# Reordering the last expert-selection, transpose and gate-building steps at the end of the routing phase

A Trainium2 kernel in Tile, reviewed for correctness before it was run.

## The reference

~~~python
import jax, jax.numpy as jnp
from jax import lax
import numpy as np
D_MODEL = 1024
BATCH = 1
SEQ = 1024
DEPTH = 1
CHUNK = 64
D_MIX = D_MODEL
D_POOL = D_MIX // 2
POOL_WINDOWS = (2, 4, 8, 16)
N_POOL_GROUPS = len(POOL_WINDOWS)
POOL_GROUP = D_POOL // N_POOL_GROUPS
D_SGU = D_MIX - D_POOL
SGU_HEADS = 4
SGU_HEAD_DIM = D_SGU // SGU_HEADS
SGU_BLOCK = 128
D_IN = D_POOL + 2 * D_SGU
PEER_HEADS = 8
N_KEYS = 128
N_EXPERTS = N_KEYS * N_KEYS
PEER_TOPK = 16
D_QUERY = 256
D_HALF = D_QUERY // 2
PEER_TOKEN_BLOCK = 128
EPS = 1e-6
kernel_name = "hybrid_pool_sgu_peer_block"
def rmsnorm(x, g):
    xf = x.astype(jnp.float32)
    y = xf * lax.rsqrt(jnp.mean(xf * xf, axis=-1, keepdims=True) + EPS)
    return (y * g.astype(jnp.float32)).astype(x.dtype)
def layernorm(x, g):
    xf = x.astype(jnp.float32)
    mu = jnp.mean(xf, axis=-1, keepdims=True)
    var = jnp.mean(jnp.square(xf - mu), axis=-1, keepdims=True)
    return ((xf - mu) * lax.rsqrt(var + EPS) * g.astype(jnp.float32)).astype(x.dtype)
def pool_mixer(a, pool_w, pool_scale):
    B, S, _ = a.shape
    af = a.astype(jnp.float32).reshape(B, S, N_POOL_GROUPS, POOL_GROUP)
    cs = jnp.cumsum(af, axis=1)
    pos = jnp.arange(S, dtype=jnp.float32)[None, :, None]
    outs = []
    for g, w in enumerate(POOL_WINDOWS):
        csg = cs[:, :, g]
        lagged = jnp.pad(csg, ((0, 0), (w, 0), (0, 0)))[:, :S]
        count = jnp.minimum(pos + 1.0, float(w))
        outs.append((csg - lagged) / count - af[:, :, g])
    d = jnp.stack(outs, axis=2).astype(a.dtype)
    y = jnp.einsum('bsgc,gcd->bsgd', d, pool_w)
    return y.reshape(B, S, D_POOL) * pool_scale
def sgu_mixer(uv, sgu_norm_g, sgu_w, sgu_b):
    B, S, _ = uv.shape
    uv = jax.nn.gelu(uv)
    u, v = uv[..., :D_SGU], uv[..., D_SGU:]
    v = layernorm(v, sgu_norm_g)
    ch = jnp.arange(SGU_BLOCK) // CHUNK
    mask = ch[None, :] <= ch[:, None]
    ws = jnp.where(mask[None], sgu_w, jnp.zeros_like(sgu_w))
    vb = v.reshape(B, S // SGU_BLOCK, SGU_BLOCK, SGU_HEADS, SGU_HEAD_DIM)
    gate = jnp.einsum('hij,bnjhc->bnihc', ws, vb) + jnp.transpose(sgu_b)[None, None, :, :, None]
    return u * gate.reshape(B, S, D_SGU)
def peer_ffn(h, wq, keys, u_tab, v_tab):
    B, S, D = h.shape
    xt = h.reshape((B * S) // PEER_TOKEN_BLOCK, PEER_TOKEN_BLOCK, D)
    def block(xb):
        T = xb.shape[0]
        q = (xb @ wq).reshape(T, PEER_HEADS, 2, D_HALF)
        s = jnp.einsum('thpd,phkd->thpk', q, keys).astype(jnp.float32)
        s_top, i_top = lax.top_k(s, PEER_TOPK)
        cand_s = s_top[:, :, 0, :, None] + s_top[:, :, 1, None, :]
        cand_i = i_top[:, :, 0, :, None] * N_KEYS + i_top[:, :, 1, None, :]
        cand_s = cand_s.reshape(T, PEER_HEADS, PEER_TOPK * PEER_TOPK)
        cand_i = cand_i.reshape(T, PEER_HEADS, PEER_TOPK * PEER_TOPK)
        best_s, best_pos = lax.top_k(cand_s, PEER_TOPK)
        idx = jnp.take_along_axis(cand_i, best_pos, axis=-1)
        gate = jax.nn.softmax(best_s, axis=-1)
        u = u_tab[idx]
        v = v_tab[idx]
        act = jax.nn.gelu(jnp.einsum('td,thkd->thk', xb, u).astype(jnp.float32))
        return jnp.einsum('thk,thkd->td', (gate * act).astype(xb.dtype), v)
    return lax.map(block, xt).reshape(B, S, D)
def setup_inputs(seed: int = 0) -> dict:
    key = jax.random.key(seed)
    ks = jax.random.split(key, 16)
    f32 = jnp.float32
    L, D = DEPTH, D_MODEL
    x = jax.random.normal(ks[0], (BATCH, SEQ, D), f32)
    norm1_g = 1.0 + 0.02 * jax.random.normal(ks[1], (L, D), f32)
    w_in = jax.random.normal(ks[2], (L, D, D_IN), f32) * D ** -0.5
    pool_w = jax.random.normal(ks[3], (L, N_POOL_GROUPS, POOL_GROUP, POOL_GROUP), f32) * POOL_GROUP ** -0.5
    pool_scale = 1.0 + 0.02 * jax.random.normal(ks[4], (L, D_POOL), f32)
    sgu_norm_g = 1.0 + 0.02 * jax.random.normal(ks[5], (L, D_SGU), f32)
    sgu_w = jax.random.normal(ks[6], (L, SGU_HEADS, SGU_BLOCK, SGU_BLOCK), f32) * SGU_BLOCK ** -0.5
    sgu_b = 1.0 + 0.02 * jax.random.normal(ks[7], (L, SGU_HEADS, SGU_BLOCK), f32)
    w_out = jax.random.normal(ks[8], (L, D_MIX, D), f32) * D_MIX ** -0.5
    norm2_g = 1.0 + 0.02 * jax.random.normal(ks[9], (L, D), f32)
    peer_wq = jax.random.normal(ks[10], (L, D, PEER_HEADS * D_QUERY), f32) * D ** -0.5
    peer_keys = jax.random.normal(ks[11], (L, 2, PEER_HEADS, N_KEYS, D_HALF), f32) * D_HALF ** -0.5
    peer_u = jax.random.normal(ks[12], (L, N_EXPERTS, D), f32) * D ** -0.5
    peer_v = jax.random.normal(ks[13], (L, N_EXPERTS, D), f32) * PEER_HEADS ** -0.5
    final_g = 1.0 + 0.02 * jax.random.normal(ks[14], (D,), f32)
    return {"x": x, "norm1_g": norm1_g, "w_in": w_in, "pool_w": pool_w,
            "pool_scale": pool_scale, "sgu_norm_g": sgu_norm_g, "sgu_w": sgu_w,
            "sgu_b": sgu_b, "w_out": w_out, "norm2_g": norm2_g, "peer_wq": peer_wq,
            "peer_keys": peer_keys, "peer_u": peer_u, "peer_v": peer_v,
            "final_g": final_g}
def reference(x, norm1_g, w_in, pool_w, pool_scale, sgu_norm_g, sgu_w, sgu_b,
              w_out, norm2_g, peer_wq, peer_keys, peer_u, peer_v, final_g):
    h = x
    for l in range(DEPTH):
        z = rmsnorm(h, norm1_g[l]) @ w_in[l]
        a = pool_mixer(z[..., :D_POOL], pool_w[l], pool_scale[l])
        b = sgu_mixer(z[..., D_POOL:], sgu_norm_g[l], sgu_w[l], sgu_b[l])
        h = h + jnp.concatenate([a, b], axis=-1) @ w_out[l]
        h = h + peer_ffn(rmsnorm(h, norm2_g[l]), peer_wq[l], peer_keys[l], peer_u[l], peer_v[l])
    return rmsnorm(h, final_g)
_drawn_inputs = setup_inputs
def setup_inputs(seed=0):
    import zlib
    import numpy as np
    out = dict(_drawn_inputs(seed))
    spreads = {}
    factors = {'pool_scale': 11.663,
     'sgu_norm_g': 17.765,
     'sgu_b': 16.108,
     'norm2_g': 9.971,
     'final_g': 8.182}
    for name, (base, spread) in spreads.items():
        noise = np.random.default_rng([zlib.crc32(name.encode()), seed]).standard_normal(out[name].shape)
        drawn = base * np.exp(spread * noise) if base else spread * noise
        out[name] = __import__('jax').numpy.asarray(drawn.astype(out[name].dtype))
    for name, factor in factors.items():
        out[name] = (out[name] * factor).astype(out[name].dtype)
    return out
~~~

## The kernel before

This version deadlocked:

~~~text
DeadlockException: Deadlock detected!
Tile lists_7660 (needed by I-7661, InstTensorCopy from kernel.py::356) is waiting for a slot of tag 'lists' (without tag= or offset=, a tile's tag is its name) of pool 'tk' (bufs=1); all of that tag's slots are held by lists_7535.
Tile eq_7625 (needed by I-7626, InstTensorTensor from kernel.py::399) is waiting for a slot of tag 'eq' (without tag= or offset=, a tile's tag is its name) of pool 'tk' (bufs=1); all of that tag's slots are held by eq_7618.
Tile key0_7616 (needed by I-7624, InstTensorTensor from kernel.py::404) is waiting for a slot of tag 'key0' (without tag= or offset=, a tile's tag is its name) of pool 'tk' (bufs=2); all of that tag's slots are held by key0_7358, key0_7488.
Tile ab1_7733 (needed by I-7738, InstTensorScalarPtr from kernel.py::393) is waiting for a slot of tag 'ab1' (without tag= or offset=, a tile's tag is its name) of pool 'tk' (bufs=1); all of that tag's slots are held by ab1_7608.
Tile h_24944 (needed by I-24945, InstDMACopy from kernel.py::479) is waiting for a slot of tag 'h' (without tag= or offset=, a tile's tag is its name) of pool 'hp' (bufs=2); all of that tag's slots are held by h_22492, h_22514.
If the tiles on a line above must be live at the same time, raise bufs= for their tag or give some of them another tag.
  line 700, in kernel: with tile.TileContext(nc, schedule_with_timeline_sim=True) as tc:
~~~

~~~python
from contextlib import ExitStack
import concourse.bass as bass
import concourse.tile as tile
from concourse import mybir
from concourse.masks import make_identity
from concourse._compat import with_exitstack
F32 = mybir.dt.float32
F32R = mybir.dt.float32r
BF16 = mybir.dt.bfloat16
I32 = mybir.dt.int32
U32 = mybir.dt.uint32
AF = mybir.ActivationFunctionType
ALU = mybir.AluOpType
AX = mybir.AxisListType
P = 128
S = 1024
D = 1024
NDC = D // P
HALF = 512
DP = 512
DS = 512
NG = 4
WINDOWS = (2, 4, 8, 16)
PH = 8
NK = 128
TK = 16
NLIST = 2 * PH
EPS = 1e-6
NEG = -3.0e38
WC = 256
CHUNKS = ((0, False), (256, False), (512, True), (768, True))
N = 256
NB = N // P
ND = sum(N for _, dense in CHUNKS if dense)
DBLK = ND // P
D0 = S - ND
GROUP = 4
TB = 4
GT = 32
GI = 4
G1, G2, G3 = 2, 4, 24
SLOW, FEW = 128, 3
EARLY = (((0,), ()), ((), (0,)))
LATE = (((1,), ()), ((2,), (1,)), ((3,), (2,)), ((), (3,)))
RUNS = ((0, 1, 16), (1, 7, 8), (8, 8, 1))
NC = sum(na * nb for _, na, nb in RUNS)
@with_exitstack
def hybrid_block(ctx: ExitStack, tc: tile.TileContext, t: dict, out: bass.AP):
    nc = tc.nc
    ctx.enter_context(nc.allow_non_contiguous_dma(reason="small per-channel vectors"))
    const = ctx.enter_context(tc.tile_pool(name="const", bufs=1))
    rt = ctx.enter_context(tc.tile_pool(name="rt", bufs=S // N))
    hp = ctx.enter_context(tc.tile_pool(name="hp", bufs=2))
    gat = ctx.enter_context(tc.tile_pool(name="gat", bufs=5))
    sp = ctx.enter_context(tc.tile_pool(name="sp", bufs=2))
    dram = ctx.enter_context(tc.tile_pool(name="dram", bufs=1, space=bass.MemoryType.DRAM))
    ps = ctx.enter_context(tc.tile_pool(name="ps", bufs=4, space=bass.MemoryType.PSUM))
    ps1 = ctx.enter_context(tc.tile_pool(name="ps1", bufs=1, space=bass.MemoryType.PSUM))
    ident = const.tile([P, P], F32, name="ident")
    make_identity(nc, ident)
    iota_a = const.tile([P, TK, PH], BF16, name="iota_a")
    nc.gpsimd.iota(iota_a, pattern=[[1, TK], [0, PH]], base=0, channel_multiplier=0,
                   allow_small_or_imprecise_dtypes=True)
    iota_k = const.tile([P, NK], F32, name="iota_k")
    nc.gpsimd.iota(iota_k, pattern=[[1, NK]], base=0, channel_multiplier=0,
                   allow_small_or_imprecise_dtypes=True)
    inv = const.tile([P, NG, TK], F32, name="inv")
    for g, w in enumerate(WINDOWS):
        for s in range(TK):
            nc.gpsimd.memset(inv[:, g, s:s + 1], 1.0 / min(s + 1, w))
    wz = []
    for i in range(2):
        z = const.tile([P, 4, 63], F32, name=f"wz{i}")
        nc.gpsimd.memset(z, 0.0)
        wz.append(z)
    def rows(ap, n):
        return bass.AP(tensor=ap.tensor, offset=ap.offset, ap=[[0, P], [1, n]])
    def vec(name, n):
        v = const.tile([P, n], F32, name=name)
        nc.sync.dma_start(v, t[name])
        return v
    g1 = vec("norm1_g", NDC)
    psc = vec("pool_scale", NG)
    sg = vec("sgu_norm_g", NG)
    ptail = const.tile([P, NG, TK], F32, name="ptail")
    g2row = const.tile([P, D], F32, name="g2row")
    xdh = const.tile([P, NDC, ND], F32R, name="xdh")
    xdl = const.tile([P, NDC, ND], F32R, name="xdl")
    hS = dram.tile([S, D], F32, name="hS")
    G = dram.tile([NK // GI, ND // GT, P, GI, GT], F32, name="G")
    def rsqrt(pool, dst, ssum, scale, n):
        v = pool.tile([P, 8], F32, name="rs_v")[:, :n]
        a = pool.tile([P, 8], F32, name="rs_a")[:, :n]
        b = pool.tile([P, 8], I32, name="rs_b")[:, :n]
        nc.vector.tensor_scalar(v, ssum, -0.5 * scale, -0.5 * EPS, op0=ALU.mult, op1=ALU.add)
        nc.vector.tensor_single_scalar(b, v.bitcast(I32), 1, op=ALU.logical_shift_right)
        nc.vector.tensor_scalar(dst.bitcast(I32), b, -1.0, float(0x5F3759DF + 0x40000000 - 0x00400000),
                                op0=ALU.mult, op1=ALU.add)
        for _ in range(3):
            nc.vector.tensor_mul(a, dst, dst)
            nc.vector.tensor_mul(a, a, v)
            nc.vector.scalar_tensor_tensor(dst, a, 1.5, dst, op0=ALU.add, op1=ALU.mult)
    def f32(r):
        return r.bitcast(F32)
    def split(hi, lo, src, by=None):
        nc.scalar.activation(hi, src, AF.Copy)
        if by is not None:
            by.tensor_sub(lo, src, f32(hi))
        else:
            nc.vector.scalar_tensor_tensor(lo, src, 1.0, f32(hi), op0=ALU.mult, op1=ALU.subtract)
    def mm3(dst, lhs, rhs, first=True, last=True):
        n = len(lhs)
        for c in range(n):
            (lh, ll), (rh, rl) = lhs[c], rhs[c]
            nc.tensor.matmul(dst, lh, rh, start=first and c == 0, stop=False)
            nc.tensor.matmul(dst, lh, rl, start=False, stop=False)
            nc.tensor.matmul(dst, ll, rh, start=False, stop=last and c == n - 1)
    routed = {}
    r2s = {}
    found = {}
    r2d = {}
    picked = {}
    turned = {}
    later = []
    def flush():
        todo = list(later)
        later.clear()
        for f in todo:
            f()
    def project(fr, name, col, xs, by_token, by):
        his, los = [], []
        for half in range(2):
            raw = fr.tile([P, 4, WC], F32, name="w_raw", bufs=2)
            nc.sync.dma_start(raw, t[name][half * HALF:(half + 1) * HALF, col:col + WC]
                              .rearrange("(c p) e -> p c e", p=P))
            hi = fr.tile([P, 4, WC], F32R, name="w_hi", bufs=3)
            lo = fr.tile([P, 4, WC], F32R, name="w_lo", bufs=3)
            split(hi, lo, raw, by)
            his.append(hi)
            los.append(lo)
        res = []
        for x in xs:
            dst = ps.tile([P, 2, N], F32, name="mm")
            for i in range(2):
                part = slice(i * P, (i + 1) * P)
                lhs, rhs = [], []
                for c in range(NDC):
                    hi, lo = his[c // 4][:, c % 4, :], los[c // 4][:, c % 4, :]
                    if by_token:
                        lhs.append((x[0][:, c, part], x[1][:, c, part]))
                        rhs.append((hi, lo))
                    else:
                        lhs.append((hi[:, part], lo[:, part]))
                        rhs.append((x[0][:, c, :], x[1][:, c, :]))
                mm3(dst[:, i, :], lhs, rhs)
            res.append(dst)
        flush()
        return res
    class Chunk:
        def __init__(self, fc, fr, tk, t0):
            self.fc, self.fr, self.tk, self.t0 = fc, fr, tk, t0
            o = t0 % ND
            self.a = xdh[:, :, o:o + N], xdl[:, :, o:o + N]
        def tmp(self, cols):
            return self.fr.tile([P, 2 * (TK + N)], F32, name="tmp", bufs=4)[:, :cols]
        def project(self, name, col, x, by_token):
            return project(self.fr, name, col, [x], by_token, nc.gpsimd if self.t0 else None)
        def mix(self):
            fc, fr, t0 = self.fc, self.fr, self.t0
            xh = fc.tile([P, NDC, N], F32R, name="xh")
            xl = fc.tile([P, NDC, N], F32R, name="xl")
            for c in range(0, NDC, 2):
                raw = self.tmp(2 * N).rearrange("p (c s) -> p c s", c=2)
                nc.sync.dma_start(raw, t["xT"][c * P:(c + 2) * P, t0:t0 + N].rearrange("(c p) s -> p c s", p=P))
                for i in range(2):
                    g = g1[:, c + i:c + i + 1]
                    nc.scalar.activation(xh[:, c + i, :], raw[:, i, :], AF.Copy, scale=g)
                    nc.vector.scalar_tensor_tensor(xl[:, c + i, :], raw[:, i, :], g, f32(xh[:, c + i, :]),
                                                   op0=ALU.mult, op1=ALU.subtract)
            x = (xh, xl)
            r1 = r1s[:, t0 // P:t0 // P + NB]
            rB = fc.tile([P, N], F32, name="rB")
            def spread():
                pr = ps.tile([P, 2, N], F32, name="mm")[:, 0, :]
                for k in range(NB):
                    nc.tensor.transpose(pr[:, k * P:(k + 1) * P], r1[:, k:k + 1].to_broadcast([P, P]), ident)
                nc.scalar.activation(rB, pr, AF.Copy)
            later.append(spread)
            rB2 = rB[:, None, :].to_broadcast([P, 2, N])
            ah, al = self.a
            vn = fc.tile([P, NB, DS], F32, name="vn")
            for q in range(2):
                pv, = self.project("w_in", DP + DS + q * WC, x, True)
                for k in range(NB):
                    nc.scalar.activation(vn[:, k, q * WC:(q + 1) * WC], pv[:, k, :], AF.Gelu_apprx_tanh,
                                         scale=r1[:, k:k + 1])
                yield
            mv = fr.tile([P, NB, 2], F32, name="mv")
            for k in range(NB):
                st = fr.tile([P, 6], F32, name="bn")
                nc.vector.bn_stats(st, vn[:, k, :])
                nc.vector.bn_aggr(mv[:, k, :], st)
            rv = fr.tile([P, NB], F32, name="rv")
            rsqrt(fr, rv, mv[:, :, 1], 1.0, NB)
            for k in range(NB):
                nc.vector.tensor_scalar(vn[:, k, :], vn[:, k, :], mv[:, k, 0:1], rv[:, k:k + 1],
                                        op0=ALU.subtract, op1=ALU.mult)
            L = TK
            for q in range(2):
                pz, = self.project("w_in", q * WC, x, False)
                z = self.tmp(2 * (L + N)).rearrange("p (e s) -> p e s", e=2)
                if t0 == 0:
                    nc.vector.memset(z[:, :, 0:L], 0.0)
                else:
                    nc.vector.tensor_copy(z[:, :, 0:L], ptail[:, 2 * q:2 * q + 2, :])
                nc.vector.tensor_mul(z[:, :, L:], pz, rB2)
                if t0 + N < S:
                    nc.vector.tensor_copy(ptail[:, 2 * q:2 * q + 2, :], z[:, :, N:N + L])
                ds = []
                for e in range(2):
                    g = 2 * q + e
                    win = WINDOWS[g]
                    cur = z[:, e]
                    k = 1
                    while k < win:
                        nxt = fc.tile([P, L + N], F32, name="sums", bufs=2)
                        lo = 2 * k - 1
                        nc.vector.tensor_add(nxt[:, lo:], cur[:, lo:], cur[:, lo - k:L + N - k])
                        cur = nxt
                        k *= 2
                    d = fc.tile([P, N], F32, name="d", bufs=3)
                    nc.vector.scalar_tensor_tensor(d, cur[:, L:], 1.0 / win, z[:, e, L:],
                                                   op0=ALU.mult, op1=ALU.subtract)
                    if t0 == 0:
                        nc.vector.tensor_mul(d[:, 0:TK], cur[:, L:L + TK], inv[:, g, :])
                        nc.vector.tensor_sub(d[:, 0:TK], d[:, 0:TK], z[:, e, L:L + TK])
                    ds.append((g, d))
                def pooled(ds=ds):
                    py = ps.tile([P, 2, N], F32, name="mm")
                    for e, (g, d) in enumerate(ds):
                        nc.tensor.matmul(py[:, e, :], pw[:, g, :], d, start=True, stop=True)
                    for e, (g, d) in enumerate(ds):
                        nc.scalar.activation(ah[:, g, :], py[:, e, :], AF.Copy, scale=psc[:, g:g + 1])
                        nc.vector.scalar_tensor_tensor(al[:, g, :], py[:, e, :], psc[:, g:g + 1], f32(ah[:, g, :]),
                                                       op0=ALU.mult, op1=ALU.subtract)
                later.append(pooled)
                yield
            for q in range(2):
                pu, = self.project("w_in", DP + q * WC, x, False)
                u = self.tmp(2 * N).rearrange("p (e s) -> p e s", e=2)
                nc.vector.tensor_mul(u, pu, rB2)
                nc.scalar.activation(u, u, AF.Gelu_apprx_tanh)
                def gated(q=q, u=u):
                    pg = ps.tile([P, 2, N], F32, name="mm")
                    gt = self.tmp(2 * N).rearrange("p (e s) -> p e s", e=2)
                    for e in range(2):
                        hd = 2 * q + e
                        for k in range(NB):
                            nc.tensor.matmul(pg[:, e, k * P:(k + 1) * P], vn[:, k, hd * P:(hd + 1) * P],
                                             wsT[:, hd, :], start=True, stop=True)
                        nc.vector.scalar_tensor_tensor(gt[:, e, :].rearrange("p (k i) -> p k i", i=P),
                                                       pg[:, e, :].rearrange("p (k i) -> p k i", i=P),
                                                       sg[:, hd:hd + 1],
                                                       sbrow[:, hd:hd + 1, :].to_broadcast([P, NB, P]),
                                                       op0=ALU.mult, op1=ALU.add)
                    nc.vector.tensor_mul(gt, u, gt)
                    split(ah[:, NG + 2 * q:NG + 2 * q + 2, :], al[:, NG + 2 * q:NG + 2 * q + 2, :], gt)
                later.append(gated)
                yield
        def stream(self, h):
            fr, t0 = self.fr, self.t0
            ah, al = self.a
            ss2 = fr.tile([P, NB], F32, name="ss2")
            for k in range(NB):
                sq = fr.tile([P, D], BF16, name="sq", bufs=1)
                nc.scalar.activation(sq, h[k], AF.Square, accum_out=ss2[:, k:k + 1])
                nc.sync.dma_start(hS[t0 + k * P:t0 + (k + 1) * P, :], h[k])
            for k in range(NB):
                nc.vector.tensor_mul(h[k], h[k], g2row)
                for q in range(2):
                    p = ps.tile([P, 4, P], F32, name="mm")
                    for c in range(4):
                        dc = 4 * q + c
                        nc.tensor.transpose(p[:, c, :], h[k][:, dc * P:(dc + 1) * P], ident)
                    dst = (slice(None), slice(4 * q, 4 * q + 4), slice(k * P, (k + 1) * P))
                    split(ah[dst], al[dst], p)
            self.r2 = rt.tile([P, NB], F32, name="r2")
            rsqrt(fr, self.r2, ss2, 1.0 / D, NB)
        def best(self, q, ks, qT):
            tk = self.tk
            pk = ps.tile([P, NB, 2, NK], F32, name="mm")
            for k in range(NB):
                top, tix = self.tops[k]
                for e in range(2):
                    nc.tensor.matmul(pk[:, k, e, :], qT[:, e, k * P:(k + 1) * P], ks[:, e, :],
                                     start=True, stop=True)
                sc = tk.tile([P, 2, NK], F32, name="sc", bufs=4)
                nc.scalar.activation(sc, pk[:, k], AF.Copy, scale=self.r2[:, k:k + 1])
                for e in range(2):
                    top16(tk, top[:, 2 * q + e, :], tix[:, 2 * q + e, :], sc[:, e, :], NK)
    def residual(chunks):
        flush()
        fc, fr = chunks[0].fc, chunks[0].fr
        hs = []
        for i, c in enumerate(chunks):
            h = [fr.tile([P, D], F32, name="h", bufs=NB) if i == 0 else
                 fc.tile([P, D], F32, name=f"h{k}", tag=("xh", "xl")[k]) for k in range(NB)]
            for k in range(NB):
                nc.sync.dma_start(h[k], t["x"][c.t0 + k * P:c.t0 + (k + 1) * P, :])
            hs.append(h)
        for q in range(4):
            po = project(fr, "w_out", q * WC, [c.a for c in chunks], True, nc.gpsimd if chunks[0].t0 else None)
            for h, p in zip(hs, po):
                for k in range(NB):
                    hq = h[k][:, q * WC:(q + 1) * WC]
                    nc.vector.tensor_add(hq, hq, p[:, k, :])
            yield
        for c, h in zip(chunks, hs):
            c.stream(h)
    def score(chunks):
        fr, tk = chunks[0].fr, chunks[0].tk
        for c in chunks:
            c.tops = []
            for k in range(NB):
                r2s[c.t0 // P + k] = c.r2[:, k:k + 1]
                top = tk.tile([P, NLIST, TK], F32, name="top", bufs=4)
                tix = tk.tile([P, NLIST, TK], U32, name="tix", bufs=4)
                c.tops.append((top, tix))
        for q in range(NLIST // 2):
            ks = fr.tile([P, 2, NK], F32, name="ks")
            nc.sync.dma_start(ks, t["keysT"][2 * q:2 * q + 2].rearrange("l e k -> e l k"))
            pq = project(fr, "wq", q * WC, [c.a for c in chunks], False, nc.gpsimd if chunks[0].t0 else None)
            for c, p in zip(chunks, pq):
                qT = c.tmp(2 * N).rearrange("p (e s) -> p e s", e=2)
                nc.scalar.activation(qT, p, AF.Copy)
                later.append(lambda c=c, q=q, ks=ks, qT=qT: c.best(q, ks, qT))
            yield
        for c in chunks:
            for k in range(NB):
                found[c.t0 // P + k] = c.tops[k]
    def top16(tk, vals, ids, src, n):
        rest = tk.tile([P, NK], F32, name="rest", bufs=2)[:, :n]
        nc.vector.max(vals[:, 0:8], src)
        nc.vector.max_index(ids[:, 0:8], vals[:, 0:8], src)
        nc.vector.match_replace(rest, vals[:, 0:8], src, NEG)
        nc.vector.max(vals[:, 8:16], rest)
        nc.vector.max_index(ids[:, 8:16], vals[:, 8:16], rest)
    def pick(tk, b):
        r2 = r2s[b]
        top, tix = found.pop(b)
        dense = b >= D0 // P
        if dense:
            r2d[b - D0 // P] = r2
        tv = top.rearrange("p (h q) k -> p h q k", q=2)
        lists = tk.tile([P, 2, TK, PH], BF16, name="lists", bufs=1)
        nc.vector.tensor_copy(lists, tix.rearrange("p (h q) k -> p q k h", q=2))
        cs = tk.tile([P, PH, NC], F32, name="cs", bufs=1)
        o = 0
        for a0, na, nb in RUNS:
            n = na * nb
            nc.vector.tensor_tensor(cs[:, :, o:o + n].rearrange("p h (a b) -> p h a b", b=nb),
                                    tv[:, :, 0, a0:a0 + na, None].to_broadcast([P, PH, na, nb]),
                                    tv[:, :, 1, None, 0:nb].to_broadcast([P, PH, na, nb]), op=ALU.add)
            o += n
        best = tk.tile([P, PH, TK], F32, name="best", bufs=1)
        pos = tk.tile([P, PH, TK], U32, name="pos", bufs=1)
        for hh in range(PH):
            top16(tk, best[:, hh, :], pos[:, hh, :], cs[:, hh, :], NC)
        gate = tk.tile([P, PH, TK], F32, name="gate", bufs=1)
        nc.vector.tensor_tensor(gate, best, best[:, :, 0:1].to_broadcast([P, PH, TK]), op=ALU.subtract)
        nc.scalar.activation(gate, gate, AF.Exp)
        den = tk.tile([P, PH], F32, name="den", bufs=1)
        nc.vector.reduce_sum(den, gate, axis=AX.X)
        nc.vector.reciprocal(den, den)
        gate_kh = (tk if dense else rt).tile([P, TK, PH], F32, name="gate_kh", bufs=2 if dense else S // P - DBLK)
        nc.vector.tensor_tensor(gate_kh, gate.rearrange("p h k -> p k h"),
                                den[:, None, :].to_broadcast([P, TK, PH]), op=ALU.mult)
        gate = gate_kh.rearrange("p k h -> p (k h)")
        def two(name, dt):
            return [tk.tile([P, TK, PH], dt, name=f"{name}{i}", bufs=2 if dt == F32 else 1) for i in range(2)]
        qi, ri = two("qr", U32)
        pos_kh = pos.rearrange("p h k -> p k h")
        nc.vector.tensor_single_scalar(qi, pos_kh, 3, op=ALU.logical_shift_right)
        nc.vector.tensor_single_scalar(ri, pos_kh, 7, op=ALU.bitwise_and)
        q, r = two("qrf", BF16)
        nc.vector.tensor_copy(q, qi)
        nc.vector.tensor_copy(r, ri)
        ab = two("ab", BF16)
        single = tk.tile([P, TK, PH], BF16, name="single", bufs=1)
        nc.vector.scalar_tensor_tensor(single, q, 9.0, r, op0=ALU.is_equal, op1=ALU.mult)
        nc.vector.tensor_scalar(ab[0], q, -1.0, 0.0, op0=ALU.add, op1=ALU.max)
        nc.vector.tensor_add(ab[0], ab[0], single)
        nc.vector.tensor_scalar(ab[1], q, 1.0, 8.0, op0=ALU.is_equal, op1=ALU.mult)
        nc.vector.tensor_add(ab[1], ab[1], r)
        nc.vector.tensor_sub(ab[1], ab[1], single)
        keys = two("key", F32)
        for i in range(2):
            eq = tk.tile([P, TK, TK, PH], BF16, name="eq", tag="eq", bufs=1)
            nc.vector.tensor_tensor(eq, iota_a[:, :, None, :].to_broadcast([P, TK, TK, PH]),
                                    ab[i][:, None].to_broadcast([P, TK, TK, PH]), op=ALU.is_equal)
            nc.vector.tensor_tensor(eq, eq, lists[:, i, :, None, :].to_broadcast([P, TK, TK, PH]), op=ALU.mult)
            for m in (8, 4, 2):
                nc.vector.tensor_add(eq[:, 0:m], eq[:, 0:m], eq[:, m:2 * m])
            nc.vector.tensor_add(keys[i], eq[:, 0], eq[:, 1])
        i1, i2 = [x.rearrange("p k h -> p (k h)") for x in keys]
        if dense:
            picked[b] = (i1, i2, gate)
        else:
            nc.vector.scalar_tensor_tensor(i1, i1, float(NK), i2, op0=ALU.mult, op1=ALU.add)
            idx = rt.tile([P, P], U32, name="idx", bufs=S // P - DBLK)
            nc.vector.tensor_copy(idx, i1)
            picked[b] = (i1,)
            routed[b] = (r2, gate, idx)
    def turn(rd, b):
        dense = b >= D0 // P
        res = []
        for src, name in zip(picked.pop(b), ("i1T", "i2T", "gateT")):
            p = ps.tile([P, HALF], F32, name="mm")[:, :P]
            nc.tensor.transpose(p, src, ident)
            d = rd.tile([P, P], F32, name=name, bufs=DBLK) if dense else rt.tile([P, P], U32, name="idxT", bufs=S // P - DBLK)
            nc.vector.tensor_copy(d, p)
            res.append(d)
        turned[b] = tuple(res)
    count = [0]
    def gather(table, ids):
        few = count[0] < SLOW or count[0] % 5 < FEW
        rowt = gat.tile([P, D], F32, name="rowt", bufs=FEW) if few else gat.tile([P, D], F32, name="rows", bufs=5 - FEW)
        count[0] += 1
        nc.gpsimd.indirect_dma_start(out=rowt, out_offset=None, in_=t[table],
                                     in_offset=bass.IndirectOffsetOnAxis(ap=ids, axis=0))
        return rowt
    def sparse_u(b):
        r2, gate, idx = routed[b]
        act = sp.tile([P, P], F32, name="act")
        h = hp.tile([P, D], F32, name="h")
        nc.sync.dma_start(h, hS[b * P:(b + 1) * P, :])
        xp = ps1.tile([P, D], F32, name="xp")
        nc.vector.scalar_tensor_tensor(xp, h, r2, g2row, op0=ALU.mult, op1=ALU.mult)
        for j in range(P):
            r = gather("peer_u", idx[:, j:j + 1])
            junk = sp.tile([P, D], BF16, name="junk", bufs=1)
            nc.vector.scalar_tensor_tensor(junk, r, 1.0, xp, op0=ALU.mult, op1=ALU.mult,
                                           accum_out=act[:, j:j + 1])
            yield
        w = sp.tile([P, P], F32, name="w")
        nc.scalar.activation(w, act, AF.Gelu_apprx_tanh)
        nc.vector.tensor_mul(w, w, gate)
        pw_ = ps1.tile([P, D], F32, name="xp")[:, :P]
        nc.tensor.transpose(pw_, w, ident)
        wT = sp.tile([P, P], F32, name="wT")
        nc.vector.tensor_copy(wT, pw_)
        routed[b] = wT
    def sparse_v(b):
        wT = routed[b]
        idxT, = turned[b]
        po = ps1.tile([P, D], F32, name="po")
        wg = wT.rearrange("p (g j) -> p g j", j=32)
        for j in range(32):
            z = wz[j % 2]
            nc.scalar.activation(z[:, :, 31:32], wg[:, :, j:j + 1], AF.Copy)
            for g in range(4):
                r = gather("peer_v", idxT[:, g * 32 + j:g * 32 + j + 1])
                for q in range(2):
                    nc.tensor.matmul(po[g * 32:(g + 1) * 32, q * HALF:(q + 1) * HALF],
                                     z[:, g, 31 - j:63 - j], r[:, q * HALF:(q + 1) * HALF],
                                     start=j == 0, stop=j == 31)
                yield
        y = hp.tile([P, D], F32, name="h")
        nc.sync.dma_start(y, hS[b * P:(b + 1) * P, :])
        nc.vector.tensor_add(y, y, po)
        finish(b, y)
    def finish(b, y):
        ss = sp.tile([P, 1], F32, name="ss3")
        sq = sp.tile([P, D], BF16, name="junk", bufs=1)
        nc.scalar.activation(sq, y, AF.Square, accum_out=ss)
        r3 = sp.tile([P, 1], F32, name="r3")
        rsqrt(sp, r3, ss, 1.0 / D, 1)
        fg = hp.tile([P, D], F32, name="h")
        nc.sync.dma_start(fg, rows(t["final_g"], D))
        nc.vector.scalar_tensor_tensor(y, y, r3, fg, op0=ALU.mult, op1=ALU.mult)
        nc.sync.dma_start(out[b * P:(b + 1) * P, :], y)
    d0 = D0 // P
    def gates_dense(gp, b):
        i1T, i2T, gT = turned[b]
        for part in range(P // GT):
            kb = (b - d0) * (P // GT) + part
            gs = gp.tile([P, NK, GT], F32, name="gs", bufs=2)
            for t0 in range(0, GT, TB):
                a = gp.tile([P, TB, NK], F32, name="oh1", bufs=2)
                c = gp.tile([P, TB, NK], F32, name="oh2", bufs=2)
                tok = part * GT + t0
                for o, iT in ((a, i1T), (c, i2T)):
                    nc.vector.tensor_tensor(o, iota_k[:, None, :].to_broadcast([P, TB, NK]),
                                            iT[:, tok:tok + TB, None].to_broadcast([P, TB, NK]), op=ALU.is_equal)
                p = ps.tile([P, TB, NK], F32, name="mm")
                for i in range(TB):
                    nc.scalar.activation(c[:, i, :], c[:, i, :], AF.Copy, scale=gT[:, tok + i:tok + i + 1])
                    nc.tensor.matmul(p[:, i, :], a[:, i, :], c[:, i, :], start=True, stop=True)
                nc.scalar.activation(gs[:, :, t0:t0 + TB].rearrange("p k i -> p i k"), p, AF.Copy)
                yield
            nc.sync.dma_start(G[:, kb].rearrange("a i b t -> i a (b t)"),
                              gs.rearrange("i (a b) t -> i a (b t)", b=GI))
    def scale(tk):
        both = tk.tile([P, 2, ND], F32, name="both", tag="eq", bufs=1)
        r2B, x = both[:, 0, :], both[:, 1, :]
        p = ps.tile([P, HALF], F32, name="mm")[:, :ND]
        for k in range(DBLK):
            nc.tensor.transpose(p[:, k * P:(k + 1) * P], r2d[k].to_broadcast([P, P]), ident)
        nc.scalar.activation(r2B, p, AF.Copy)
        for c in range(NDC):
            nc.gpsimd.tensor_add(x, f32(xdh[:, c, :]), f32(xdl[:, c, :]))
            nc.gpsimd.tensor_mul(x, x, r2B)
            split(xdh[:, c, :], xdl[:, c, :], x, nc.gpsimd)
    def dense():
        v_rows = t["peer_v"].rearrange("(a b) d -> b a d", b=NK)
        xd = [(xdh[:, c, :], xdl[:, c, :]) for c in range(NDC)]
        with (tc.tile_pool(name="da", bufs=2, reuse_waits="tile") as da,
              tc.tile_pool(name="dp", bufs=2, reuse_waits="tile") as dp):
            hD = []
            for k in range(DBLK):
                hk = da.tile([P, D], F32, name=f"hD{k}", bufs=1)
                nc.sync.dma_start(hk, hS[D0 + k * P:D0 + (k + 1) * P, :])
                hD.append(hk)
            def down(grp):
                for k in range(DBLK):
                    for q in range(2):
                        p = ps.tile([P, HALF], F32, name="mm")
                        mm3(p, [(wh[:, k * P:(k + 1) * P], wl[:, k * P:(k + 1) * P]) for wh, wl, _, _ in grp],
                            [(vh[:, q * HALF:(q + 1) * HALF], vl[:, q * HALF:(q + 1) * HALF])
                             for _, _, vh, vl in grp])
                        hq = hD[k][:, q * HALF:(q + 1) * HALF]
                        nc.vector.tensor_add(hq, hq, p)
            grp = []
            for c in range(NK):
                raw = dp.tile([P, NDC, P], F32, name="raw", bufs=3)
                nc.sync.dma_start(raw, t["uT"][c])
                uh = dp.tile([P, NDC, P], F32R, name="uh")
                ul = dp.tile([P, NDC, P], F32R, name="ul")
                split(uh, ul, raw)
                raw = dp.tile([P, D], F32, name="raw", bufs=3)
                nc.sync.dma_start(raw, v_rows[c])
                vh = dp.tile([P, D], F32R, name="vh", bufs=GROUP + 1)
                vl = dp.tile([P, D], F32R, name="vl", bufs=GROUP + 1)
                split(vh, vl, raw)
                if c % GI == 0:
                    gc = da.tile([P, ND // GT, GI, GT], F32, name="gc")
                    nc.sync.dma_start(gc.rearrange("i k b t -> i k (b t)"),
                                      G[c // GI].rearrange("k i b t -> i k (b t)"))
                p = ps.tile([P, HALF], F32, name="mm")[:, :ND]
                mm3(p, [(uh[:, i, :], ul[:, i, :]) for i in range(NDC)], xd)
                a = dp.tile([P, ND], F32, name="a", bufs=4)
                nc.scalar.activation(a, p, AF.Gelu_apprx_tanh)
                nc.vector.tensor_mul(a.rearrange("i (k t) -> i k t", t=GT), a.rearrange("i (k t) -> i k t", t=GT), gc[:, :, c % GI, :])
                wh = da.tile([P, ND], F32R, name="wh", bufs=GROUP + 1)
                wl = da.tile([P, ND], F32R, name="wl", bufs=GROUP + 1)
                split(wh, wl, a)
                grp.append((wh, wl, vh, vl))
                if len(grp) == GROUP:
                    down(grp)
                    grp = []
                yield c
            if grp:
                down(grp)
            for k in range(DBLK):
                finish(d0 + k, hD[k])
    def sparse(phases):
        for us, vs in phases:
            parts = [sparse_u(b) for b in us] + [sparse_v(b) for b in vs]
            while parts:
                for p in list(parts):
                    if next(p, True):
                        parts.remove(p)
                    else:
                        yield
    with tc.tile_pool(name="rd", bufs=DBLK) as rd, tc.tile_pool(name="tk", bufs=1) as tk:
        with tc.tile_pool(name="fr", bufs=2) as fr:
            fcs = ExitStack()
            fc = fcs.enter_context(tc.tile_pool(name="fc", bufs=1, side="right"))
            pw = fc.tile([P, NG, P], F32, name="pw")
            wsT = fc.tile([P, NG, P], F32, name="wsT")
            sbrow = fc.tile([P, NG, P], F32, name="sbrow")
            def consts():
                nc.sync.dma_start(wsT, t["sgu_wT"])
                nc.vector.memset(wsT[P // 2:P, :, 0:P // 2], 0.0)
                nc.sync.dma_start(sbrow.rearrange("p g i -> p (g i)"), rows(t["sgu_b"], NG * P))
                nc.sync.dma_start(pw, t["pool_w"].rearrange("g c d -> c g d"))
                nc.sync.dma_start(g2row, rows(t["norm2_g"], D))
            consts()
            r1s = const.tile([P, S // P], F32, name="r1s")
            ss1 = const.tile([P, S // P], F32, name="ss1")
            def stats(lo, hi):
                for b in range(lo, hi):
                    xk = fr.tile([P, D], F32, name="h", bufs=NB)
                    nc.sync.dma_start(xk, t["x"][b * P:(b + 1) * P, :])
                    sq = fr.tile([P, D], BF16, name="sq", bufs=1)
                    nc.scalar.activation(sq, xk, AF.Square, accum_out=ss1[:, b:b + 1])
                rsqrt(fr, r1s[:, lo:hi], ss1[:, lo:hi], 1.0 / D, hi - lo)
            def chain(*gens):
                for g in gens:
                    yield from g
            def chosen(*blocks):
                for b in blocks:
                    pick(tk, b)
                    yield
            def turned_late(*blocks):
                for b in blocks:
                    turn(rd, b)
                    yield
            def weave(main, n, *sides):
                for i in range(n):
                    next(main, None)
                    for s, first, steps, over in sides:
                        for _ in range(steps * min(max(i + 1 - first, 0), over) // over
                                       - steps * min(max(i - first, 0), over) // over):
                            next(s, None)
                for s, _, steps, _ in ((main, 0, 0, 0), *sides):
                    if steps != G3:
                        for _ in s:
                            pass
            cs = [Chunk(fc, fr, tk, t0) for t0, _ in CHUNKS]
            stats(0, NB)
            first = cs[0].mix()
            next(first)
            stats(NB, S // P)
            weave(first, 6)
            def through(*chunks):
                return chain(residual(chunks), score(chunks))
            weave(through(cs[0]), 12)
            flush()
            pick(tk, 0)
            pick(tk, 1)
            weave(cs[1].mix(), 6)
            weave(cs[2].mix(), 6, (turned_late(0, 1), 3, 2, 3))
            weave(through(cs[1], cs[2]), 12)
            flush()
            weave(cs[3].mix(), 6, (chosen(4, 5), 0, 2, 2))
            flush()
            fcs.close()
            gps = ExitStack()
            gp = gps.enter_context(tc.tile_pool(name="gp", bufs=1, side="right", reuse_waits="tile"))
            def gates(*blocks):
                return chain(*(gates_dense(gp, b) for b in blocks))
            g45 = gates(4, 5)
            weave(through(cs[3]), 12, (turned_late(4, 5), 0, 2, G2), (g45, G2, G3, 12 - G2))
            flush()
            for b in (2, 3, 6, 7):
                pick(tk, b)
                for _ in range(G1):
                    next(g45, None)
            for _ in g45:
                pass
            turn(rd, 6)
            turn(rd, 7)
            scale(tk)
            turn(rd, 2)
            turn(rd, 3)
            for _ in gates(6, 7):
                pass
        gps.close()
    for _ in sparse(EARLY):
        pass
    gathered = sparse(LATE)
    steps = P * sum(len(us) + len(vs) for us, vs in LATE)
    done = 0
    for c in dense():
        while done * NK < (c + 1) * steps:
            next(gathered, None)
            done += 1
    for _ in gathered:
        pass
def kernel(x, norm1_g, w_in, pool_w, pool_scale, sgu_norm_g, sgu_w, sgu_b, w_out, norm2_g,
           peer_wq, peer_keys, peer_u, peer_v, final_g):
    import numpy as np
    import concourse.bacc as bacc
    from concourse.bass_utils import run_bass_kernel_spmd
    c = np.ascontiguousarray
    x2 = np.asarray(x)[0]
    arrays = {
        "x": c(x2),
        "xT": c(x2.T),
        "norm1_g": c(np.asarray(norm1_g)[0].reshape(NDC, P).T),
        "w_in": c(np.asarray(w_in)[0]),
        "pool_w": c(np.asarray(pool_w)[0]),
        "pool_scale": c(np.asarray(pool_scale)[0].reshape(NG, P).T),
        "sgu_norm_g": c(np.asarray(sgu_norm_g)[0].reshape(NG, P).T),
        "sgu_wT": c(np.asarray(sgu_w)[0].transpose(2, 0, 1)),
        "sgu_b": c(np.asarray(sgu_b)[0]),
        "w_out": c(np.asarray(w_out)[0]),
        "norm2_g": c(np.asarray(norm2_g)[0]),
        "wq": c(np.asarray(peer_wq)[0]),
        "keysT": c(np.asarray(peer_keys)[0].transpose(1, 0, 3, 2).reshape(NLIST, P, NK)),
        "peer_u": c(np.asarray(peer_u)[0]),
        "uT": c(np.asarray(peer_u)[0].reshape(NK, NK, NDC, P).transpose(1, 3, 2, 0)),
        "peer_v": c(np.asarray(peer_v)[0]),
        "final_g": c(np.asarray(final_g)),
    }
    nc = bacc.Bacc("TRN2", target_bir_lowering=False, num_devices=1)
    t = {k: nc.dram_tensor(k, a.shape, F32, kind="ExternalInput").ap() for k, a in arrays.items()}
    out = nc.dram_tensor("out", (S, D), F32, kind="ExternalOutput").ap()
    with tile.TileContext(nc, schedule_with_timeline_sim=True) as tc:
        hybrid_block(tc, t, out)
    r = run_bass_kernel_spmd(nc, [arrays], core_ids=[0])
    return r.results[0]["out"].reshape(1, S, D)
~~~

## The change

The tail of the routing phase must select experts for blocks 2, 3, 6 and 7, transpose the selections, rescale the dense activations and build the dense gate table. The new order handles the dense blocks 6 and 7 first, so that `turn(rd, 6)` and `turn(rd, 7)` give back the two `key` slots before the sparse blocks 2 and 3 take them. The vector-heavy `pick(tk, 2)` and `pick(tk, 3)` are placed between `gates(6)` and `gates(7)`, where gate building can overlap them. The transposes of blocks 2 and 3 close the phase, ahead of the sparse gathers.

~~~diff
--- before.py
+++ after.py
@@ -642,21 +642,25 @@
                 return chain(*(gates_dense(gp, b) for b in blocks))
             g45 = gates(4, 5)
             weave(through(cs[3]), 12, (turned_late(4, 5), 0, 2, G2), (g45, G2, G3, 12 - G2))
             flush()
-            for b in (2, 3, 6, 7):
+            for b in (6, 7):
                 pick(tk, b)
                 for _ in range(G1):
                     next(g45, None)
             for _ in g45:
                 pass
             turn(rd, 6)
             turn(rd, 7)
             scale(tk)
+            for _ in gates(6):
+                pass
+            pick(tk, 2)
+            pick(tk, 3)
+            for _ in gates(7):
+                pass
             turn(rd, 2)
             turn(rd, 3)
-            for _ in gates(6, 7):
-                pass
         gps.close()
     for _ in sparse(EARLY):
         pass
     gathered = sparse(LATE)
~~~

## The check

The check is the build for the chip, then a run in the instruction-level simulator with its race detector on. The run must end, and the outputs must be finite and agree with the reference within bounds. The ways it can end:

A. it passes
B. a data race: two accesses to the same memory (SBUF, PSUM or DRAM) that nothing orders, a PSUM bank conflict among them
C. a semaphore race: a wait that different increments can meet, or an increment or clear that is not ordered with a wait and can change what the wait sees
D. deadlock or hang: instructions wait on each other for ever, whether the build finds the cycle, the simulator stops, or the run times out
E. NaN or inf turns up in an output or on the way
F. wrong values: finite, but they differ from the reference by more than the check allows
G. a read of memory that was never written or still holds another tile's data, or an access out of bounds
H. the build refuses the kernel: no space, an operand or instruction that the hardware rules do not allow, or a check of the builder such as low-precision accumulation
I. the chip stops the program with an error

## The review, before the run

**The earlier deadlock.** `two("key", F32)` gives `key0` and `key1` two slots each. The old order picked 2, 3, 6, 7 and turned 6, 7, 2, 3. Keys 2 and 3 filled both slots until `turn(rd, 2)`. That call's `mm` tile must be first written after that of `turn(rd, 6)`, which needs key 6. The stuck `lists`, `eq` and `ab1` tiles are parts of picks queued behind it. The `h` line fits the y tile of `sparse_v(3)` waiting behind the y and `fg` tiles of block 2, which wait for `idxT` of block 2.

**Test applied.** A cycle needs a tile whose slot holder has its last accessor later in the code than the waiting tile's first write, or in that same instruction. The tags listed below are checked for this.

- `key0`/`key1`, 2 slots: the pick order is now 0, 1, 4, 5, 6, 7, 2, 3. Turns of 0 and 1 sit in `weave(cs[2].mix(), ...)`, before `chosen(4, 5)`. Turns of 4 and 5 run in the first four steps of the `through(cs[3])` weave, before `pick(tk, 6)`. Turns of 6 and 7 precede `pick(tk, 2)`. At most two keys are live.
- `gate_kh` in `tk`, 2 slots: only 4, 5 and then 6, 7, with a turn between the pairs. Blocks 0 to 3 use the four `rt` slots.
- `top`/`tix`, 4 slots: blocks 2, 3, 6 and 7 are live together after the last score, which is exactly four.
- `eq`, 1 slot: `pick(7)`, then `both` in `scale`, then `pick(2)`, strictly in code order. Both shapes are 4096 bytes per partition.
- `lists`, `cs`, `best`, `pos`, `gate`, `qr`, `ab`: one pick at a time, with no reader after the pick ends.
- `mm`, 4 banks: `turn`, `scale` and `gates_dense` each drain their tile before the next. With `xp` and `po` at two banks each, the total is eight.
- `gs`, `oh1`, `oh2`: one gate generator runs at a time; `for _ in g45` ends before `gates(6)` starts.
- `h` in `hp`, 2 slots: y and `fg` are the largest pair, and each `h` is finished once `xp` is written.
- `wT`, 2 slots: block b+1 is produced while block b is consumed.

**Data dependences of the new order.**
- `scale` needs `r2d[0..3]`, set by picks 4 to 7, all earlier.
- `gates(6)` and `gates(7)` read `turned[6]` and `turned[7]` lazily, after the turns.
- `found` and `picked` are popped once per block.
- `sparse_u` reads `routed[2]` and `routed[3]`, and `sparse_v` reads `turned[2]` and `turned[3]`; all are set before `sparse(LATE)`.
- `scale` rewrites `xdh`/`xdl` after the last score projection; the next reader is `dense`.
- `g45` has 64 steps: 24 in the weave, 4 between picks and 36 in the drain. None is lost, so all of `G` is written.

**Scopes.** `pick(tk, ...)` and `turn(rd, ...)` still lie inside their pools, and `gp` closes afterwards. Pool sizes and shapes do not change, so space is as in the build that reached scheduling.

**Indices and numerics.** `RUNS` gives 16+56+8=80 candidates and covers every (a+1)(b+1)≤16. The decode gives a=0 for q=0 and 1, q-1 for q=2 to 8, and 8+r for q=9; b comes out right. Indices up to 127 are exact in BF16. The combined index of at most 16383 is below 2^24, where the Trainium skill's VectorE page says fp32 arithmetic on integers is exact. In `po`, each `start` covers its own quadrant and bank.

**Races.** All accesses to SBUF, PSUM, `hS` and `G` go through tiles; the reorder adds no untracked access.

**Least trust.** The `key` occupancy around `pick(tk, 2)` and the `top` occupancy before `pick(tk, 6)` have no spare slot, though the counts close. Beyond that, the failing build never ran, so values and the reuse of pool space by `da`/`dp` rest on reading alone.

A 0.85, B 0.02, C 0.01, D 0.05, E 0.01, F 0.03, G 0.01, H 0.01, I 0.01

Forecast: A.

## The result

The version passed the check.

## Why

The earlier report fixes the cycle. Within one pick, `lists` precedes `ab1` by 73 numbers: 7535 to 7608, and 7660 to 7733. So lists_7535, ab1_7608, key0_7616 and eq_7618 belong to one pick, and lists_7660 to the next. The old tail picked 2, 3, 6, 7, and the `key0` tiles of earlier blocks were turned before it. A third `key0` waiting behind two held ones, with one more pick behind it, makes the holders blocks 2 and 3 and the waiter block 6.

In code order the writes of `key0` for 2 and 3 come first, then that for 6, then `turn(rd, 6)`, then `turn(rd, 2)`. Block 6 waits for the slot of block 2, which only `turn(rd, 2)` gives back. The `mm` tile of that call is first written after the one of `turn(rd, 6)`, which reads the key of block 6. The `lists`, `eq` and `ab1` lines follow from the stuck pick.

**`key0` in the new order.** Blocks 6 and 7 take the two slots. `turn(rd, 6)` and `turn(rd, 7)` read them, and only then does the code reach `pick(tk, 2)` and `pick(tk, 3)`. Every holder's last read precedes the waiting tile's first write, and `turn(rd, 2)` still follows `turn(rd, 6)`, now in the same order as the picks. Moving the picks and then the turns of 2 and 3 above the turns of 6 and 7 would close a cycle again: the `mm` tile of `turn(rd, 2)` would need key 2, which waits for a slot that a later turn frees (not run). `key1` binds less: a sparse pick reads it for the last time itself, in `nc.vector.scalar_tensor_tensor(i1, i1, float(NK), i2, op0=ALU.mult, op1=ALU.add)`.

**`top` and `tix`.** Delaying blocks 2 and 3 keeps their lists alive longer. Blocks 2, 3, 6 and 7 fill `bufs=4` exactly, and no score comes after `through(cs[3])`, so nothing waits for a fifth slot. A further chunk scored before `pick(tk, 6)` would have found no free slot.

**`eq`.** `scale` borrows the single slot through `tag="eq"`. Pick 7 precedes it and pick 2 follows it, so the slot passes on in code order, 4096 bytes each time.

**`G`.** `g45` has 2·4·8 = 64 steps: 24 in the weave, 2 after each of the two picks, 36 in `for _ in g45`. The loop over picks shrank from four to two, and the drain takes the difference. Without the drain, part of `G` would be read unwritten (not run).

**Data for the sparse phases.** `routed[2]`, `routed[3]`, `turned[2]` and `turned[3]` are all set before `sparse(LATE)`. `scale` needs `r2d` of blocks 4 to 7 only, and pick 7 sets the last.

**PSUM.** `mm` has four banks and `xp` and `po` two each, eight in all. Each `mm` tile in this tail is drained without waiting for a later one.

The passing run shows that this order builds, ends and agrees with the reference. It does not separate the two moves made together: the new order of picks and turns, and the placing of picks 2 and 3 between `gates(6)` and `gates(7)`. The other order with `gates(6, 7)` left at the end was not run. No timing is shown, so whether the overlap pays is open.

## On a chip

No chip run is shown. The Trainium skill's ScalarE page gives measured table errors on trn2, up to 165 ULP for exp; nothing shown says whether the simulator reproduces them, so agreement with the reference is open there, and so is speed.

## The review in hindsight

The forecast was right. The deciding step was the test for a tile "whose slot holder has its last accessor later in the code than the waiting tile's first write", applied to `key0`, `top`, `eq` and the other tags with counts.

One reading of the old report was off. The review says the `h` line fits "the y tile of `sparse_v(3)` waiting". Counting lines from 404, the `keys[i]` add, puts 479 at `nc.sync.dma_start(fg, rows(t["final_g"], D))` in `finish`, so the waiter is an `fg`. The holders fit as named: from h_22492 to h_22514 is exactly one `y`, its load and add, and the start of `finish`. `LATE` has 6·128 = 768 steps, all taken by the last trip of the dense loop, so the tail of `sparse_v(3)` runs only after `dense()` ends. The next `h` after the pair of block 2 is therefore the `fg` of the first dense `finish`. The review never counted to line 479.

"Keys 2 and 3 filled both slots" is true of `key0` only; a sparse pick frees `key1` itself. Neither point changes the forecast.

## What to carry to other kernels

When work is reordered around a tag with few slots, list the order of first writes beside the order of the reads that free the slots. A second tag that fixes the order of those freeing steps, such as a shared PSUM tag, can close a cycle when the two orders differ. After moving a consumer later, recount every tile it keeps alive, and check that shortened interleave loops still have a drain that takes the remaining steps.
